# A change to a kernel

A Trainium2 kernel in Tile. Each change is traced through the code before it is run; then its result is given, and at the end why.

## The inputs

From the reference program:

~~~python
D_MODEL = 1024
BATCH = 1
SEQ = 512
DEPTH = 2
GRID_W = 64
NA_HEADS = 8
NA_HEAD_DIM = 64
NA_WIDTH = NA_HEADS * NA_HEAD_DIM
NA_ROWS = 8
NA_COLS = 16
Q_BLOCK_COLS = 16
KEY_BAND_COLS = Q_BLOCK_COLS + NA_COLS
N_COL_BLOCKS = GRID_W // Q_BLOCK_COLS
F_GROUPS = 4
F_GROUP_DIM = 128
F_WIDTH = F_GROUPS * F_GROUP_DIM
IN_COLS = 3 * NA_WIDTH + F_WIDTH + 2 * D_MODEL
D_FF = 2816
RMS_EPS = 1e-6
kernel_name = "hybrid_na_fnet_macaron_encoder"
_drawn_inputs = setup_inputs
def setup_inputs(seed: int = 0) -> dict:
    key = jax.random.key(seed)
    ks = jax.random.split(key, 20)
    L, D, F = DEPTH, D_MODEL, D_FF
    def w(k, shape, fan_in, mult=1.0):
        return jax.random.normal(k, shape, jnp.float32) * (mult * fan_in ** -0.5)
    def gain(k, shape):
        return 1.0 + 0.05 * jax.random.normal(k, shape, jnp.float32)
    return {
        "x": jax.random.normal(ks[0], (BATCH, SEQ, D), jnp.float32),
        "ffn1_norm": gain(ks[1], (L, D)),
        "ffn1_w_in": w(ks[2], (L, D, 2 * F), D),
        "ffn1_w_out": w(ks[3], (L, F, D), F),
        "mix_norm": gain(ks[4], (L, D)),
        "mix_w_in": w(ks[5], (L, D, IN_COLS), D),
        "mix_gate_bias": 0.1 * jax.random.normal(ks[6], (L, 2, D), jnp.float32),
        "na_rpb": 0.5 * jax.random.normal(ks[7], (L, NA_HEADS, 2 * NA_ROWS - 1, 2 * NA_COLS - 1), jnp.float32),
        "na_w_out": w(ks[8], (L, NA_WIDTH, D), NA_WIDTH),
        "f_w_out": w(ks[9], (L, F_WIDTH, D), F_WIDTH),
        "mix_w_o": w(ks[10], (L, D, D), D),
        "ffn2_norm": gain(ks[11], (L, D)),
        "ffn2_w_in": w(ks[12], (L, D, 2 * F), D),
        "ffn2_w_out": w(ks[13], (L, F, D), F),
        "final_norm": gain(ks[14], (D,)),
    }
def setup_inputs(seed=0):
    import zlib
    import numpy as np
    out = dict(_drawn_inputs(seed))
    spreads = {}
    factors = {'mix_gate_bias': 2.792}
    for name, (base, spread) in spreads.items():
        noise = np.random.default_rng([zlib.crc32(name.encode()), seed]).standard_normal(out[name].shape)
        drawn = base * np.exp(spread * noise) if base else spread * noise
        out[name] = __import__('jax').numpy.asarray(drawn.astype(out[name].dtype))
    for name, factor in factors.items():
        out[name] = (out[name] * factor).astype(out[name].dtype)
    return out
~~~

## The kernel

This version passes the check below. Parts that the changes do not touch are left out, as marked.

~~~python
from contextlib import ExitStack, nullcontext
import numpy as np
import concourse.bass as bass
import concourse.tile as tile
from concourse import mybir
from concourse._compat import with_exitstack
F32 = mybir.dt.float32
F32R = mybir.dt.float32r
BF16 = mybir.dt.bfloat16
I32 = mybir.dt.int32
AF = mybir.ActivationFunctionType
ALU = mybir.AluOpType
AX = mybir.AxisListType
P = 128
D = 1024
T = 512
L = 2
DT = D // P
# ... lines 19 to 21 left out
ROWS, GW, CB = 8, 64, 8
NH, DH = 8, 64
EPS = 1e-6
NEG = -1.0e30
# ... lines 26 to 37 stand in the diff
CHUNK = (((0, 1, 10), (2, 3, 4, 5), (6, 7, 8, 9)), ((11, 12, 13), (14, 15, 16, 17), (18, 19, 20, 21)))
PLACE = {f: (h, c, i) for h in range(2) for c in range(3) for i, f in enumerate(CHUNK[h][c])}
def _granules():
    names, at = [], {}
    def put(*key):
        at[key] = len(names)
# ... lines 44 to 80 left out
):
    nc = tc.nc
    V, S, G, PE = nc.vector, nc.scalar, nc.gpsimd, nc.tensor
    cp = ctx.enter_context(tc.tile_pool(name="cp", bufs=1))
    sp = ctx.enter_context(tc.tile_pool(name="sp", bufs=1))
    np_ = ctx.enter_context(tc.tile_pool(name="np", bufs=1))
    wp = ctx.enter_context(tc.tile_pool(name="wp", bufs=1))
# ... lines 88 to 91 left out
    def nm(s):
        uid[0] += 1
        return f"{s}_{uid[0]}"
    def slot(dt=F32, s="k", shape=(4, 256)):
        return kp.tile([P, *shape], dt, tag="k", name=nm(s), bufs=23)
    def hilo(s):
        t = slot(F32R, s, (2, T))
        return t[:, 0, :], t[:, 1, :]
    def bank(s="ps"):
        return pp.tile([P, T], F32, tag="ps", name=nm(s))
# ... lines 102 to 107 left out
    ones = cp.tile([P, 1], F32, tag="ones", name="ones")
# ... lines 109 to 113 left out
    for _ in range(WARM):
        PE.matmul(pw, warm[:, 0:P], warm, start=True, stop=True)
    class Raw:
        def __init__(self, key, n=1024, plus=None):
            self.key, self.n, self.plus, self.t = key, n, plus, None
        def load(self, parts=1):
            if self.t is None:
                self.t = raw_pool[0](self.n)
                for c in range(0, self.n, self.n // parts):
                    cs = slice(c, c + self.n // parts)
                    nc.sync.dma_start(out=self.t[:, cs], in_=wst[GRAN_AT[self.key]][:, cs])
                if self.plus:
                    G.dma_start(out=self.t, in_=wst[GRAN_AT[self.plus]][:, 0 : self.n], accum_op=ALU.add)
    class Item:
        def __init__(self, raw, add=None, neg=False, stage=0, parts=1, pieces=1, then=None, op=ALU.add, kept=False):
# ... lines 129 to 134 left out
        def prep(self):
            n = self.raw.n
            if self.kept:
                hi, lo = slot(F32R, "whi", (1024,))[:, 0:n], slot(F32R, "wlo", (1024,))[:, 0:n]
            else:
                hi = wp.tile([P, 1024], F32R, tag="whi", name=nm("whi"), bufs=3)[:, 0:n]
                lo = wp.tile([P, 1024], F32R, tag="wlo", name=nm("wlo"), bufs=3)[:, 0:n]
            t = self.raw.t
            if self.add:
                V.tensor_tensor(t, t, self.add.t, self.op)
            if self.neg:
                S.activation(hi, t, AF.Copy, scale=-1.0)
                V.scalar_tensor_tensor(lo, t, -1.0, hi.bitcast(F32), ALU.mult, ALU.subtract)
            else:
                for c in range(0, n, n // self.parts):
                    cs = slice(c, c + n // self.parts)
                    self.last = split(hi[:, cs], lo[:, cs], t[:, cs])
            if self.then:
                G.dma_start(out=t, in_=wst[GRAN_AT[self.then]][:, 0:n], accum_op=ALU.add)
            self.out = (hi, lo)
    def stage_items():
        items, st = [], 0
        def add(*a, **k):
            items.append(Item(*a, stage=st, **k))
        def strassen(s, name, idx, sizes, order, dma=False):
            r = {}
            for q, q2 in (("a", None), ("b", None), ("c", "a"), ("d", "c")):
                r[q] = [
                    Raw((s, name(q), idx, g), n, q2 and (s, name(q2), idx, g)) for g, n in enumerate(sizes)
                ]
            d2 = [Raw((s, name("d"), idx, g), n) for g, n in enumerate(sizes)]
            for m in order:
                for g in range(len(sizes)):
                    a, b, c, d = [r[q][g] for q in "abcd"]
                    if m == 1:
                        add(a, neg=True)
                    elif m == 2:
                        add(b)
                    elif m == 3:
                        add(d, None if dma else b)
                    elif m == 4:
                        add(d2[g])
                    elif m == 5:
                        add(d, then=a.key if dma else None)
                    elif m == 6:
                        add(d, None if dma else a, then=b.key if dma else None)
                    else:
                        add(c)
        def out_sizes(c):
            return (1024, 512) if c == 0 else (1024, 1024)
        def ffn(s):
            first = not items
            for g in range(4):
                add(Raw((s, "cl", g)), parts=2 if first and g < 2 else 1, pieces=2 if first and g == 0 else 1)
            for j in range(NB):
                order = (1, 2, 5, 6, 7, 3, 4) if s == (0, 1) and j == 0 else (1, 5, 6, 2, 7, 3, 4)
                strassen(s, lambda q: q, j, (1024, 1024), order)
            for order in ((1,), (2,), (5, 6, 7, 3), (4,)):
                for c in range(3):
                    strassen(s, lambda q: "o" + q, c, out_sizes(c), order)
        for l in range(L):
            ffn((l, 1))
# ... lines 197 to 204 stand in the diff
                add(Raw((s, "um", g)), Raw((s, "un", g)), op=ALU.subtract)
            for g in range(8):
                add(Raw((s, "qk", g)))
# ... lines 208 to 218 stand in the diff
            ffn((l, 2))
        return items
    class Stream:
# ... lines 222 to 225 left out
        def fetch(self, to):
            n = len(self.items)
            while self.loaded < min(to, n) and self.items[self.loaded].stage <= self.stage:
                self.items[self.loaded].load()
                self.loaded += 1
        def prep(self, to):
            n = len(self.items)
            while self.prepped < min(to, n) and self.items[self.prepped].stage <= self.stage:
                self.fetch(self.prepped + FETCH)
                self.items[self.prepped].prep()
                self.prepped += 1
        def enter(self, stage):
            self.stage = stage
            self.fetch(self.prepped + FETCH)
        def finish_stage(self):
            self.prep(len(self.items))
        def next(self):
            self.prep(self.pos + 1 + AHEAD)
            it = self.items[self.pos]
            self.pos += 1
            return it.out
    ws = Stream()
    raw_pool = [None]
    def mm3(ps, lh, ll, rh, rl, start, stop, again=False):
        PE.matmul(ps, lh, rh, start=start, stop=False, skip_group_check=again)
        PE.matmul(ps, lh, rl, start=False, stop=False, skip_group_check=again)
        PE.matmul(ps, ll, rh, start=False, stop=stop, skip_group_check=again)
    def split(hi, lo, src, scale=None):
        if scale is None:
            S.activation(hi, src, AF.Copy)
            return V.tensor_tensor(lo, src, hi.bitcast(F32), ALU.subtract)
        S.activation(hi, src, AF.Copy, scale=scale)
        return V.scalar_tensor_tensor(lo, src, scale, hi.bitcast(F32), ALU.mult, ALU.subtract)
    def small(s, n=8):
        return sp.tile([P, 8], F32, tag=s, name=nm(s), bufs=2)[:, 0:n]
# ... lines 261 to 265 left out
        for _ in range(3):
# ... lines 267 to 272 left out
    class Norm:
# ... lines 274 to 283 left out
        def squares(self, i, j, bs=(0, 1)):
            for tb in [2 * j + b for b in bs]:
                junk = sp.tile([P, T], BF16, tag="junk", name=nm("junk"), bufs=2)
                k = 4 * i + tb
                S.activation(junk, x[:, tb, i * T : (i + 1) * T], AF.Square, accum_out=self.ssq[:, k : k + 1])
# ... lines 289 to 292 left out
        def given(self, i, k, src):
# ... lines 294 to 296 left out
            for j in range(2):
                if (i, j) not in self.raw:
                    self.raw[i, j] = slot(F32, "xr")
                V.tensor_scalar(self.raw[i, j][:, k, :], src[:, j * 256 : (j + 1) * 256], g, None, ALU.mult)
        def later(self, *quads):
            self.due += quads
        def settle(self):
# ... lines 304 to 309 stand in the diff
            raw = self.raw[i, j] = slot(F32, "xr")
            for k2 in range(2):
                tr = bank("tr").rearrange("p (a b) -> p a b", a=2)
                for k in range(2):
                    d = (4 * i + 2 * k2 + k) * P
                    for b in range(2):
                        src = self.xn[2 * j + b] if self.mix else x[:, 2 * j + b, :]
                        PE.transpose(tr[:, k, b * P : (b + 1) * P], src[:, d : d + P], ident)
# ... lines 318 to 333 stand in the diff
        def inverse(self, tb):
            a, b = self.ssq[:, tb : tb + 1], self.ssq[:, 4 + tb : 5 + tb]
            e, f = small("e", 1), small("ef", 1)
            V.tensor_scalar(e, a, 1.0 / D, EPS, ALU.mult, ALU.add)
# ... lines 338 to 349 left out
        def roots(self, a, n):
            ms, self.r, t = small("ms", n), small("r", n), small("rt", n)
            V.tensor_tensor(ms, self.ssq[:, a : a + n], self.ssq[:, 4 + a : 4 + a + n], ALU.add)
            yield
            V.tensor_scalar(ms, ms, 1.0 / D, EPS, ALU.mult, ALU.add)
            yield
            yield from rsqrt(ms, self.r, t)
# ... lines 357 to 360 left out
    def product(ps, acts, kts, start, stop=True, again=False, hook=None, by_block=False):
        h, l, off = acts
        i = 0
        if by_block:
            w = [ws.next() for _ in range((len(kts) + 1) // 2)]
            for b in range(2):
                for i, kt in enumerate(kts):
                    c, z = slice(off + b * P, off + (b + 1) * P), slice(i % 2 * T, (i % 2 + 1) * T)
# ... lines 369 to 374 stand in the diff
            n = min(2, len(kts) - i)
            wh = wh.rearrange("p (a b) -> p a b", b=T)
            wl = wl.rearrange("p (a b) -> p a b", b=T)
            for b in range(2):
                for k in range(n):
                    c = slice(off + b * P, off + (b + 1) * P)
                    lh, ll = h[:, kts[i + k], c], l[:, kts[i + k], c]
# ... lines 382 to 388 left out
    def product_T(ps, acts, start, again=False):
# ... lines 390 to 404 left out
    def parts(src, s):
        h, l = slot(F32R, s + "h"), slot(F32R, s + "l")
        split(h, l, src)
        return h, l, 0
# ... lines 409 to 417 left out
    def stage_ffn(norm, nxt, late):
        hx, lx = norm.h, norm.l
        at = {}
# ... lines 421 to 451 left out
        raw = norm.raw
# ... lines 453 to 458 left out
        first = norm.idx == 0
        if not first:
            norm.rstd()
        with tc.manual_schedule(engines={mybir.EngineType.DVE, mybir.EngineType.Activation}) if first else nullcontext():
# ... lines 463 to 478 left out
        acts = {
            1: (hx[0], lx[0], 0), 2: (hx[1], lx[1], 0), 3: (hx[1], lx[1], 256), 4: (hx[0], lx[0], 256),
            5: t1, 6: t2, 7: t3,
        }
# ... lines 483 to 517 left out
        def update(ps, i, j, sign, bs=(0, 1)):
            for b in bs:
                v = x[:, 2 * j + b, i * T : (i + 1) * T]
                V.scalar_tensor_tensor(v, ps[b], 0.5 * sign, v, ALU.mult, ALU.add)
# ... lines 522 to 533 left out
        made = {}
        def make(i):
            if i < len(steps) and i not in made:
                m, c, f = steps[i]
                made[i] = hl(f(), c, f"c{m}")
# ... lines 539 to 551 left out
        for jb in range(NB):
# ... lines 553 to 581 left out
            if jb == NB - 1:
                make(0)
                make(1)
# ... lines 585 to 602 stand in the diff
            )
            if i == 0:
                settle_at()
# ... lines 606 to 613 stand in the diff
            if i == 6 and not late and not nxt.mix:
                nxt.quad(0, 0)
            if m == 4 and c == 1:
                update(ps[1], 1, 0, 1)
# ... lines 618 to 641 left out
            elif late:
# ... lines 643 to 645 left out
                ):
# ... lines 647 to 673 left out
                    for _ in chain[1]:
                        pass
                    scaled(nxt, 1, 0)
                    whole(nxt, 1, 1)
# ... lines 678 to 685 stand in the diff
        c = slice(0, D) if i is None else slice(i * T, (i + 1) * T)
        return ob[tb][:, c], x[:, tb, c], gf[0][:, c], out[:, tb, c]
    def gained(tb, i):
        if tb not in ob:
            ob[tb] = slot(F32, "o", (D,))
        o_, v, g, _ = half(tb, i)
        V.tensor_tensor(o_, v, g, ALU.mult)
    def scaled(norm, tb, i=None):
        o_, _, _, to = half(tb, i)
        S.activation(o_, o_, AF.Copy, scale=norm.inv[tb])
        (S if i is not None else nc.sync).dma_start(out=to, in_=o_)
    def whole(norm, tb, i):
        o_, v, g, to = half(tb, i)
# ... lines 699 to 704 stand in the diff
        dfs = mp.tile([P, 2, 2, KC + HALF], F32R, tag="dft", name=nm("dft"), bufs=1)
        fc = mp.tile([P, C_N], F32R, tag="fc", name=nm("fc"), bufs=1)
        hx, lx = norm.h, norm.l
        xs = [(norm.h[i][:, k, :], norm.l[i][:, k, :]) for i in range(2) for k in range(4)]
# ... lines 709 to 712 left out
        def proj_T():
            ps = bank()
            wh, wl = ws.next()
            for kt in range(DT):
# ... lines 717 to 773 stand in the diff
            for g, kts in enumerate(UK):
                wh, wl = [z.rearrange("p (a b) -> p a b", b=UC) for z in ws.next()]
                for n, kt in enumerate(kts):
                    i, k = divmod(kt, 4)
                    for b in range(2):
                        c = slice(b * P, (b + 1) * P)
                        mm3(
                            ps[b][:, 0:UC], hp[i][0][:, k, c], hp[i][1][:, k, c], wh[:, n, :], wl[:, n, :],
                            kt == 0, kt == DT - 1,
# ... lines 783 to 788 stand in the diff
            V.tensor_tensor(t[32:34, 0:UC], px[0:2, 0:UC], t[0:2, 0:UC].bitcast(F32), ALU.subtract)
            ux.append(t)
            for b in range(2):
                t = slot(F32R, "ue", (2, UC))
# ... lines 793 to 795 left out
            for g in range(2):
                wh, wl = [z.rearrange("p (a b) -> p a b", b=HALF) for z in ws.next()]
                for b in range(2):
                    c = slice(b * P, (b + 1) * P)
                    for k in range(4):
                        mm3(
                            ps[b][:, 0:HALF], hm[g][0][:, k, c], hm[g][1][:, k, c], wh[:, k, :], wl[:, k, :],
                            g == 0 and k == 0, g == 1 and k == 3,
                        )
            for b in range(2):
                t = slot(F32R, "uo", (2, HALF))
                split(t[:, 0, :], t[:, 1, :], ps[b][:, 0:HALF])
                uo.append(t)
        ce, co, cx, pf, qf, p64 = [], [], [], [], [], []
        def low_rows(ps, s, lows, highs=()):
            t = tmp(F32R, s=s)
            G.memset(t.bitcast(F32), 0.0)
            for z in (0, *highs):
                S.activation(t[z : z + 4, 0:KC], ps[0:4, 0:KC], AF.Copy)
            V.tensor_tensor(t[lows : lows + 4, 0:KC], ps[0:4, 0:KC], t[0:4, 0:KC].bitcast(F32), ALU.subtract)
            return t
        def four_pos():
            alt = fc[0:34, C_K : C_K + KC]
            for gp in range(3):
                cs = slice(gp * P, (gp + 1) * P) if gp < 2 else slice(HALF, UC)
                ps = bank()
                to = ps[0 : cs.stop - cs.start, 0:KC]
# ... lines 823 to 840 left out
        def four_ch():
# ... lines 842 to 846 left out
            PE.matmul(px[0:4, 0:KC], fc[0:36, C_X4 : C_X4 + 4], cx[0][0:36, 0:KC], start=False, stop=True)
            p64.append(low_rows(px, "p64", 64, (32,)))
            for gp in range(2):
                ps = bank()
                to = ps[:, 0:KC]
                mm3(to, fc[:, C_COS : C_COS + P], fc[:, C_COS + P : C_COS + 2 * P], ce[gp][:, 0, :], ce[gp][:, 1, :], True, False)
                PE.matmul(to, fc[0:36, C_X + gp * P : C_X + gp * P + P], cx[0][0:36, 0:KC], start=False, stop=True)
                t = slot(F32R, "pf", (2, KC))
                split(t[:, 0, :], t[:, 1, :], to)
                pf.append(t)
                ps = bank()
                to = ps[:, 0:HALF]
                mm3(to, fc[:, C_SIN : C_SIN + P], fc[:, C_SIN + P : C_SIN + 2 * P], co[gp][:, 0, :], co[gp][:, 1, :], True, True)
                t = slot(F32R, "qf", (2, HALF))
                split(t[:, 0, :], t[:, 1, :], to)
# ... lines 862 to 876 stand in the diff
            (qh, ql), (kh, kl) = q[hp], k[hp]
            ps = [bank(), bank()]
            for jj in range(2):
                j = 2 * pr + jj
                ks = slice(BAND[j] * 64, BAND[j] * 64 + 256)
                qs = slice(j * P, (j + 1) * P)
                for i, (a, b) in enumerate(((qh, kh), (qh, kl), (ql, kh))):
                    for e in range(2):
                        r = slice(64 * e, 64 * e + 64)
                        PE.matmul(
                            ps[e][:, jj * 256 : (jj + 1) * 256], a[r, qs], b[r, ks], start=i == 0, stop=i == 2
                        )
            s_ = [tmp(s="s"), tmp(s="s")]
# ... lines 890 to 912 stand in the diff
            for jj in range(2):
                pt = bank()
                for e in range(2):
# ... lines 916 to 920 left out
                hi, lo = hilo("p")
# ... lines 922 to 924 left out
        def att_out(i, p_):
            hp, pr = divmod(i, 2)
# ... lines 927 to 940 left out
        def att_step(i):
            if 0 <= i - 2 < 8:
                att_out(i - 2, pt_.pop(i - 2))
            if 0 <= i - 1 < 8:
                pt_[i - 1] = att_trans(sc.pop(i - 1))
            if i < 8:
                sc[i] = att_scores(i)
        fs, ns = {}, {}
        def f_fill():
            w64 = slot(F32R, "w64", (1024,))
            G.memset(w64.bitcast(F32), 0.0)
            r64 = slot(F32, "r64", (1024,))
            nc.sync.dma_start(out=r64[0:4], in_=wst[GRAN_AT[(l, 0), "fx", 0]][0:4])
            for z in (0, 64):
                S.activation(w64[z : z + 4], r64[0:4], AF.Copy)
            V.tensor_tensor(w64[32:36], r64[0:4], w64[0:4].bitcast(F32), ALU.subtract)
            for i in range(2):
                (eh, el), (oh, ol) = ws.next(), ws.next()
                for cb in range(4):
                    if cb % 2 == 0:
                        fs[i, cb // 2] = slot(F32, "fs", (2, T))
                    pe, po = bank(), bank()
                    for gp in range(2):
                        c = slice(gp * T + cb * P, gp * T + cb * P + P)
                        mm3(pe[:, 0:KC], eh[:, c], el[:, c], pf[gp][:, 0, :], pf[gp][:, 1, :], gp == 0, False)
# ... lines 966 to 977 left out
        def n_rows(w, cb):
            ps = bank()
            for kt, (h_, l_) in enumerate(o):
                wh, wl = w[kt // 2]
                c = slice(kt % 2 * T + cb * P, kt % 2 * T + cb * P + P)
                mm3(ps, wh[:, c], wl[:, c], h_, l_, kt == 0, kt == 3)
            return ps
        def fill_n(i, w):
            for cb in range(4):
# ... lines 987 to 993 stand in the diff
                        to[:, cb, :], src[cb // 2][:, cb % 2 * 256 : cb % 2 * 256 + 256], AF.Tanh,
                        scale=0.5, bias=gb[:, l, which, 4 * i + cb : 4 * i + cb + 1],
                    )
                return to
            def arg(src, which):
                t = src.rearrange("p a (b c) -> p (a b) c", b=2)
                return tanh(t, [src[:, 0, :], src[:, 1, :]], which)
            def gated(t, y, j):
# ... lines 1002 to 1008 stand in the diff
            def with_f(t, j):
                gated(t, fs, j)
                gf[j] = t
                both(j)
            def with_n(t, j):
                if (i, 0) in ns:
# ... lines 1015 to 1021 stand in the diff
                    s1 = snap(pa)
                elif m == 5:
                    pb = pair("B")
                    product_T(pb, acts[5], True)
                    sb = snap(pb)
                elif m == 6:
                    product_T(pa, acts[6], False, again=True)
                    s2 = snap(pa)
                elif m == 2:
# ... lines 1031 to 1037 stand in the diff
                    with_f(arg(sb, 1), 1)
                elif m == 3:
                    product_T(pb, acts[3], False, again=True)
                    less(pb, s2)
                    with_n(arg(s2, 0), 1)
                else:
                    product_T(pa, acts[4], False, again=True)
# ... lines 1045 to 1051 stand in the diff
                for j in (1, 0):
                    g = ga[j][:, cb, :]
# ... lines 1054 to 1065 stand in the diff
            for z in range(2):
                src = bass.AP(
                    tensor=vd.tensor, offset=vd.offset + (b + z) * 8 * 2 * T,
                    ap=[[GW * 2 * T, ROWS], [2 * T, 8], [1, 2 * T]],
                )
                nc.sync.dma_start(out=t[64 * z : 64 * z + 64].bitcast(F32), in_=src.bitcast(F32))
# ... lines 1072 to 1096 stand in the diff
            for z in range(2):
                V.tensor_tensor(t[z], p[z], q[z], ALU.subtract)
                yield t
# ... lines 1100 to 1105 left out
        def low(h, src, s):
            l_ = slot(F32R, s + "l")
            V.tensor_tensor(l_, src, h.bitcast(F32), ALU.subtract)
            return h, l_, 0
        with tc.manual_schedule(engines={mybir.EngineType.DVE, mybir.EngineType.Activation}):
# ... lines 1111 to 1119 left out
            next(third)
            acts[6] = low(h2, t12, "t2")
            t3, _ = next(third)
# ... lines 1123 to 1135 stand in the diff
        merge(1, ga1, gf1, w)
        m10, m11 = ga1
        pa = pair("wA")
# ... lines 1139 to 1152 left out
        product(pa, a6, K4, False, again=True)
        put(pa, 0, 1, -1)
        a4 = combo(m10, m10, m00, ALU.subtract, "m4")
        product(pa, a7, K4, False, again=True)
# ... lines 1157 to 1159 left out
        product(pb, a3, K4, False, again=True)
        put(pb, 0, 1, 1)
        nxt.squares(0, 1)
        product(pa, a4, K4, False, again=True, hook=lambda: nxt.quad(0, 1))
        put(pa, 1, 0, 1)
        nxt.squares(1, 0)
        nxt.later((1, 1), (1, 0))
    def put(ps, i, j, sign):
# ... lines 1168 to 1173 stand in the diff
        return scope_pool[0].tile([P, 1024], F32, tag="raw", name=nm("raw"), bufs=9)[:, 0:n]
    def mix_raw(n):
        return slot(F32, "raw", (1024,))[:, 0:n]
    scope_pool = [None]
    def swap_pools(kind, fetch=True):
        if scope[0]:
            scope[0].close()
        scope[0] = ExitStack()
        name = nm("stage")
# ... lines 1183 to 1191 stand in the diff
    S.dma_start(out=gb, in_=gbias)
    V.tensor_single_scalar(gb, gb, 0.5, ALU.mult)
    swap_pools(0, False)
    norm = Norm(0)
    with tc.manual_schedule(engines={mybir.EngineType.SP}):
        for kts in ((0,), (1,), (2, 3), (4, 5), (6, 7)):
            src = slot(F32, "xt", (2, T))[:, 0 : len(kts), :]
# ... lines 1199 to 1208 left out
        nxt = Norm(3 * l + 1)
        stage_ffn(norm, nxt, False)
        norm, nxt = nxt, Norm(3 * l + 2)
        stage_mixer(l, norm, nxt)
        norm, nxt = nxt, Norm(3 * l + 3)
        stage_ffn(norm, nxt, l == L - 1)
        norm = nxt
# ... lines 1216 to 1248 left out
        _, v, u, ga, gf = np.split(wi, [1024, 1536, 2048, 3072], axis=1)
# ... lines 1250 to 1254 left out
        first, last = ug[..., 0:64], np.zeros((DT, P, 4, 64), np.float32)
# ... lines 1256 to 1267 left out
        first, last = wf[:, 0:64], np.zeros((4, 64, D), np.float32)
# ... lines 1269 to 1291 left out
    hi = _round12(a)
# ... lines 1293 to 1299 left out
    dft = np.stack(_pair(full)).reshape(2, 2, P, KC + HALF).transpose(0, 2, 1, 3)
# ... lines 1301 to 1304 left out
    for at, f in ((C_COS, np.cos), (C_SIN, np.sin)):
# ... lines 1306 to 1309 left out
        gp, a = divmod(g, 2)
# ... lines 1311 to 1316 left out
    return np.ascontiguousarray(dft), four, np.eye(P, dtype=np.float32)
# ... lines 1318 to 1325 left out
        ws = np.clip(qc - 8, 0, 48)
# ... lines 1327 to 1344 left out
    dft, four, ident = _constants()
# ... lines 1346 to 1355 left out
~~~

## The check

Each version is built for the chip and then run in the instruction-level simulator with its race detector on. The run must end, and the outputs must be finite and agree with the reference within bounds. A version can fail by a data race, a semaphore race, a deadlock, NaN or inf, wrong values, a read of memory that it has not written, or a refusal by the build. The simulator fills memory that was never written with NaN and refuses most reads of bytes that still belong to an earlier tile. Tile gives a tile its slot at its first write; tiles of one tag take their slots in the order in which the code first writes them, while other ready work may be reordered; a deadlock over slots is found when the kernel is built.

## Change 1, to the kernel above

~~~diff
--- before.py
+++ after.py
@@ -26,12 +26,14 @@
 WARM = 9
 AHEAD = 2
 ORDER = (1, 5, 2, 6, 7, 3, 4)
+ORDER_0 = (1, 2, 5, 6, 7, 3, 4)
 FETCH = 8
 BAND = (0, 1, 3, 4)
 HALF = T // 2
 KC = HALF + 2
 UC = HALF + 4
 UK = ((0, 1, 2), (3, 4, 5), (6, 7))
+VG = (2, 3, 0, 1)
 C_COS, C_SIN, C_ALT, C_X, C_X4, C_K = 0, 256, 512, 520, 776, 780
 C_N = C_K + KC
 NB = 5
@@ -197,8 +199,8 @@
             st += 1
             s = (l, 0)
             two = (1024, 1024)
-            for g in range(4):
-                add(Raw((s, "v", g)), kept=True)
+            for g in VG:
+                add(Raw((s, "v", g)), kept=g == VG[0])
             for g in range(3):
                 add(Raw((s, "up", g), UC * len(UK[g]), (s, "uq", g)))
             for g in range(2):
@@ -208,11 +210,12 @@
             for i in range(2):
                 add(Raw((s, "fp", i), 1024, (s, "fq", i)))
                 add(Raw((s, "fp", i)), Raw((s, "fq", i)), op=ALU.subtract)
-            st += 1
+            strassen(s, lambda q: "g" + q, 0, two, ORDER_0[0:2], True)
             for g in range(2):
                 add(Raw((s, "n", 0, g)))
-            for i in range(2):
-                strassen(s, lambda q: "g" + q, i, two, ORDER, True)
+            st += 1
+            strassen(s, lambda q: "g" + q, 0, two, ORDER_0[2:], True)
+            strassen(s, lambda q: "g" + q, 1, two, ORDER, True)
             for g in range(2):
                 add(Raw((s, "n", 1, g)))
             strassen(s, lambda q: "w" + q, 0, two, ORDER, True)
@@ -304,6 +307,9 @@
             while self.due:
                 self.quad(*self.due.pop(0))
         def quad(self, i, j):
+            for _ in self.quad_steps(i, j, True):
+                pass
+        def quad_steps(self, i, j, whole=False):
             self.tiles(i)
             js = slice(j * 256, (j + 1) * 256)
             hq, lq = self.h[i][:, :, js], self.l[i][:, :, js]
@@ -318,16 +324,22 @@
                 for k in range(2):
                     kt = 2 * k2 + k
                     S.activation(raw[:, kt, :], tr[:, k, :], AF.Copy, scale=self.gain(4 * i + kt))
-            split(hq, lq, raw)
-        def scale(self, j):
-            with tc.high_priority():
-                for _ in self.roots(2 * j, 2):
-                    pass
+            yield
+            if whole:
+                split(hq, lq, raw)
+                return
+            S.activation(hq, raw, AF.Copy)
+            yield
+            V.tensor_tensor(lq, raw, hq.bitcast(F32), ALU.subtract)
+        def scale(self, j, i, by_dve=False):
             for b in range(2):
-                t = self.xn[2 * j + b] = slot(F32, "xn", (D,))
-                for i in range(2):
-                    c = slice(i * T, (i + 1) * T)
-                    S.activation(t[:, c], x[:, 2 * j + b, c], AF.Copy, scale=self.r[:, b : b + 1])
+                if 2 * j + b not in self.xn:
+                    self.xn[2 * j + b] = slot(F32, "xn", (D,))
+                t, v = [z[:, i * T : (i + 1) * T] for z in (self.xn[2 * j + b], x[:, 2 * j + b, :])]
+                if by_dve:
+                    V.tensor_scalar(t, v, self.r[:, b : b + 1], None, ALU.mult)
+                else:
+                    S.activation(t, v, AF.Copy, scale=self.r[:, b : b + 1])
         def gain(self, kt):
             c = self.idx * DT + kt
             return gn[:, c : c + 1]
@@ -369,6 +381,8 @@
                     wh, wl = w[i // 2]
                     last = stop and i == len(kts) - 1
                     mm3(ps[b], h[:, kt, c], l[:, kt, c], wh[:, z], wl[:, z], start and i == 0, last, again)
+                if hook and b == 0:
+                    hook()
             return
         while i < len(kts):
             wh, wl = ws.next()
@@ -585,18 +599,46 @@
             product(pa, acts[4], K4, False, again=True)
             times(z1, pa, 0)
             late_at += [(z2, 1, f0, 4), (z1, 0, f0, 4)]
+        def last_part(i, to):
+            written.append(tc.manual_schedule(engines=WRITTEN))
+            written[-1].__enter__()
+            raw_pool[0] = mix_raw
+            ws.enter(ws.stage + 1)
+            n = [list(range(len(CHUNK[0][c]))) for c in range(3)]
+            def root():
+                make(i + 2)
+                for _ in nxt.roots(2, 2):
+                    pass
+            product(to, made.pop(i), n[0], False, False, True, hook=root)
+            def scaled_half():
+                for k in (1, 0):
+                    nxt.scale(1, k)
+            product(to, made.pop(i + 1), n[1], False, False, True, hook=scaled_half)
+            update(ps[1], 1, 0, 1)
+            nxt.quad(1, 1)
+            lower = []
+            def between():
+                lower.append(nxt.quad_steps(0, 1))
+                next(lower[0])
+            product(to, made.pop(i + 2), n[2], False, True, True, by_block=True, hook=between)
+            update(to, 1, 0, 1, (0,))
+            nxt.squares(1, 0, (0,))
+            next(lower[0])
+            update(to, 1, 0, 1, (1,))
+            nxt.squares(1, 0, (1,))
+            for _ in lower[0]:
+                pass
         ps = {}
         for i, (m, c, _) in enumerate(steps):
             make(i)
             if i:
                 make(i + 1)
+            if m == 4 and nxt.mix:
+                last_part(i, ps[7])
+                break
             key = {6: 1, 4: 7}.get(m, m)
             if key not in ps:
                 ps[key] = pair(f"o{key}")
-            if m == 4 and c == 0 and nxt.mix:
-                make(i + 2)
-                ws.finish_stage()
-                swap_pools(1)
             product(
                 ps[key], made.pop(i), list(range(len(CHUNK[0][c]))), c == 0 and m in (1, 2, 3, 5, 7), c == 2,
                 m in (4, 6), by_block=late and i == len(steps) - 1,
@@ -606,8 +648,6 @@
             if m == 4 and c == 0 and not late:
                 with tc.manual_schedule(engines={mybir.EngineType.DVE, mybir.EngineType.Activation}):
                     make(i + 2)
-                    if nxt.mix:
-                        nxt.scale(1)
                     nxt.quad(1, 1)
                     nxt.quad(0, 1)
             make(i + 2)
@@ -678,8 +718,7 @@
             else:
                 update(ps[7], 1, 0, 1)
                 nxt.squares(1, 0)
-                if not nxt.mix:
-                    nxt.later((1, 0))
+                nxt.later((1, 0))
     gf = [None]
     ob = {}
     def half(tb, i=None):
@@ -699,6 +738,7 @@
         V.scalar_tensor_tensor(o_, v, norm.inv[tb], g, ALU.mult, ALU.mult)
         nc.sync.dma_start(out=to, in_=o_)
     def stage_mixer(l, norm, nxt):
+        swap_pools(1)
         mp = mix_pool[0]
         def tmp(dt=F32, s="x"):
             return mp.tile([P, T], dt, tag="tmp", name=nm(s), bufs=8)
@@ -717,57 +757,64 @@
                 c = slice(kt * P, (kt + 1) * P)
                 mm3(ps, wh[:, c], wl[:, c], *xs[kt], kt == 0, kt == DT - 1)
             return ps
-        def parted(ps, s, order, **n):
-            hi, lo = hilo(s)
-            src = ps.rearrange(f"p (r b c) -> p {order}", r=ROWS, **n)
-            hv, lv = [z.rearrange(f"p ({order}) -> p {order}", r=ROWS, **n) for z in (hi, lo)]
-            split(hv, lv, src)
-            return hi, lo
         vd = dp.tile([T, 2, T], F32R, tag="vd", name=nm("vd"))
+        hp, hm, ex = [], [], []
         def proj_V():
             pss = {}
-            w = []
-            def some(cs, g):
+            w = {}
+            def some(cs, g, first, last):
                 for k, (wh, wl) in enumerate(wide(w[g])):
                     kt = 2 * g + k
                     for c in cs:
                         lh, ll = [z[:, c * P : (c + 1) * P] for z in xs[kt]]
-                        mm3(pss[c], lh, ll, wh, wl, kt == 0, kt == DT - 1)
+                        mm3(pss[c], lh, ll, wh, wl, first and k == 0, last and k == 1)
             def done(c):
                 t = slot(F32R, "v", (2, T))
                 split(t[:, 0, :], t[:, 1, :], pss[c])
                 nc.sync.dma_start(out=vd[c * P : (c + 1) * P].bitcast(F32), in_=t.bitcast(F32))
-            norm.scale(0)
+            ws.prep(ws.pos + 3)
+            for _ in norm.roots(0, 2):
+                pass
+            norm.scale(0, 0, True)
+            norm.scale(0, 1)
             pss[2], pss[3] = bank(), bank()
-            for g in range(4):
-                w.append(ws.next())
-                some((2, 3), g)
-                if g in (1, 2):
-                    norm.quad(g - 1, 0)
+            low = []
+            for n, g in enumerate(VG):
+                w[g] = ws.next()
+                some((2, 3), g, n == 0, n == 3)
+                if n >= 2:
+                    low.append(norm.quad_steps(n - 2, 0))
+                    next(low[-1])
+                    next(low[-1])
+            for z in low:
+                for _ in z:
+                    pass
+            folds = [slot(F32, "ht"), slot(F32, "ht")]
+            for i in range(2):
+                a, b, t = norm.raw[i, 0], norm.raw[i, 1], folds[i]
+                V.tensor_tensor(t[:, :, 1:HALF], a[:, :, 1:HALF], b[:, :, HALF - 1 : 0 : -1], ALU.add)
+                V.tensor_copy(t[:, :, 0:1], a[:, :, 0:1])
+                hp.append(parts(t, "hp"))
             done(2)
             done(3)
-            fold()
             pss[0], pss[1] = bank(), bank()
-            for g in range(4):
-                some((0, 1), g)
+            for n, g in enumerate(VG[::-1]):
+                some((0, 1), g, n == 0, n == 3)
+                if n == 0:
+                    for i in range(2):
+                        e = sp.tile([P, 4, 2], F32R, tag=f"ex{i}", name=nm("ex"), bufs=1)
+                        for z, src in enumerate((hx, lx)):
+                            S.activation(e[:, :, z : z + 1], src[i][:, :, HALF : HALF + 1], AF.Copy)
+                        ex.append(e)
+                if n in (0, 1):
+                    ws.prep(ws.pos + 1 + n)
+                if n > 1:
+                    a, b = norm.raw[n - 2, 0], norm.raw[n - 2, 1]
+                    V.tensor_tensor(a[:, :, 1:HALF], a[:, :, 1:HALF], b[:, :, HALF - 1 : 0 : -1], ALU.subtract)
+                    hm.append(parts(a, "hm"))
+            ws.prep(ws.pos + 3)
             done(0)
             done(1)
-        hp, hm, ex = [], [], []
-        def fold():
-            for i in range(2):
-                a, b = norm.raw[i, 0], norm.raw[i, 1]
-                e = slot(F32R, "ex", (4, 2))
-                for z, src in enumerate((hx, lx)):
-                    S.activation(e[:, :, z : z + 1], src[i][:, :, HALF : HALF + 1], AF.Copy)
-                ex.append(e)
-                t = slot(F32, "ht")
-                V.tensor_tensor(t[:, :, 1:HALF], a[:, :, 1:HALF], b[:, :, HALF - 1 : 0 : -1], ALU.add)
-                V.tensor_copy(t[:, :, 0:1], a[:, :, 0:1])
-                V.tensor_tensor(a[:, :, 1:HALF], a[:, :, 1:HALF], b[:, :, HALF - 1 : 0 : -1], ALU.subtract)
-                for src, to in ((t, hp), (a, hm)):
-                    h, l_ = slot(F32R, "hh"), slot(F32R, "hl")
-                    split(h, l_, src)
-                    to.append((h, l_))
         ue, uo, ux = [], [], []
         def proj_U():
             ps, px = pair("ue"), bank("ux")
@@ -783,6 +830,7 @@
                         )
                     PE.matmul(px[0:2, 0:UC], ex[i][:, k, :], wh[:, n, :], start=kt == 0, stop=False)
                     PE.matmul(px[0:2, 0:UC], ex[i][:, k, :], wl[:, n, :], start=False, stop=kt == DT - 1)
+            ws.prep(ws.pos + 2)
             t = tmp(F32R, s="ux")
             G.memset(t.bitcast(F32), 0.0)
             S.activation(t[0:2, 0:UC], px[0:2, 0:UC], AF.Copy)
@@ -862,15 +910,20 @@
                 qf.append(t)
         o, q, k, bms = [], {}, {}, {}
         def proj_q(hp):
-            q[hp] = parted(proj_T(), "q", "b r c", b=4)
+            q[hp] = hilo("q")
+            hv, lv = [z.rearrange("p (j r c) -> p j r c", j=4, r=ROWS) for z in q[hp]]
+            split(hv, lv, proj_T().rearrange("p (r j c) -> p j r c", r=ROWS, j=4))
         def proj_k(hp):
-            k[hp] = parted(proj_T(), "k", "b r c", b=8)
+            k[hp] = hilo("k")
+            hv, lv = [z.rearrange("p (b r c) -> p b r c", b=8, r=ROWS) for z in k[hp]]
+            split(hv, lv, proj_T().rearrange("p (r b c) -> p b r c", r=ROWS, b=8))
             o.append(hilo("o"))
         def bias_for(hp):
             bms[hp] = []
             for e in range(2):
                 res = mp.tile([P, 3, 256], F32, tag="bm", name=nm("bm"), bufs=4)
                 nc.sync.dma_start(out=res, in_=near[l, 2 * hp + e])
+                G.tensor_single_scalar(res, res, DH**0.5, ALU.mult)
                 bms[hp].append(res)
         def att_scores(i):
             hp, pr = divmod(i, 2)
@@ -890,23 +943,23 @@
             nmx = sp.tile([P, 4], F32, tag="nmx", name=nm("nmx"), bufs=4)
             sm = sp.tile([P, 4], F32, tag="sm", name=nm("sm"), bufs=4)
             rs = sp.tile([P, 4], F32, tag="rs", name=nm("rs"), bufs=4)
-            for e in range(2):
-                near_ = bms[hp][e][:, pr : pr + 2, :].rearrange("p a b -> p (a b)")
-                V.scalar_tensor_tensor(s_[e], ps[e], DH**-0.5, near_, ALU.mult, ALU.add)
-                V.tensor_reduce(
-                    nmx[:, 2 * e : 2 * e + 2], s_[e].rearrange("p (a k) -> p a k", a=2), AX.X, ALU.max, negate=True
+            quarters = [(e, jj, slice(jj * 256, (jj + 1) * 256), 2 * e + jj) for e in range(2) for jj in range(2)]
+            for e, jj, c, z in quarters:
+                V.tensor_tensor_reduce(
+                    s_[e][:, c], ps[e][:, c], bms[hp][e][:, pr + jj, :], -(DH**-0.5), 3.0e38, ALU.add, ALU.min,
+                    nmx[:, z : z + 1],
                 )
-            for e in range(2):
-                for jj in range(2):
-                    c, z = slice(jj * 256, (jj + 1) * 256), 2 * e + jj
-                    S.activation(
-                        s_[e][:, c], s_[e][:, c], AF.Exp, bias=nmx[:, z : z + 1], accum_out=sm[:, z : z + 1]
-                    )
-                V.reciprocal(rs[:, 2 * e : 2 * e + 2], sm[:, 2 * e : 2 * e + 2])
-                se = s_[e].rearrange("p (a k) -> p a k", a=2)
-                V.tensor_tensor(
-                    se, se, rs[:, 2 * e : 2 * e + 2].unsqueeze(2).to_broadcast([P, 2, 256]), ALU.mult
+            for e, jj, c, z in quarters:
+                S.activation(
+                    s_[e][:, c], s_[e][:, c], AF.Exp, scale=-1.0, bias=nmx[:, z : z + 1], accum_out=sm[:, z : z + 1]
                 )
+                if jj:
+                    V.reciprocal(rs[:, 2 * e : 2 * e + 2], sm[:, 2 * e : 2 * e + 2])
+            se = s_[0].rearrange("p (a k) -> p a k", a=2)
+            V.tensor_tensor(se, se, rs[:, 0:2].unsqueeze(2).to_broadcast([P, 2, 256]), ALU.mult)
+            for jj in range(2):
+                c = slice(jj * 256, (jj + 1) * 256)
+                S.activation(s_[1][:, c], s_[1][:, c], AF.Copy, scale=rs[:, 2 + jj : 3 + jj])
             return s_
         def att_trans(s_):
             res = []
@@ -987,7 +1040,7 @@
                 if cb % 2 == 0:
                     ns[i, cb // 2] = slot(F32, "ns", (2, T))
                 S.activation(ns[i, cb // 2][:, cb % 2, :], n_rows(w, cb), AF.Copy)
-        def gate_block(i, acts, after):
+        def gate_block(i, acts, order, after, ga, gf):
             def tanh(to, src, which):
                 for cb in range(4):
                     S.activation(
@@ -1002,7 +1055,6 @@
                 for q in range(2):
                     v = t[:, 2 * q : 2 * q + 2, :]
                     V.scalar_tensor_tensor(v, v, 1.0, y[i, q][:, :, j * 256 : (j + 1) * 256], ALU.add, ALU.mult)
-            gf, ga = [None, None], [None, None]
             def both(j):
                 if (i, 0) in ns and gf[j] is not None and ga[j] is not None:
                     V.tensor_tensor(ga[j], ga[j], gf[j], ALU.add)
@@ -1015,7 +1067,7 @@
                     gated(t, ns, j)
                 ga[j] = t
                 both(j)
-            for m in ORDER:
+            for m in order:
                 if m == 1:
                     pa = pair("A")
                     product_T(pa, acts[1], True)
@@ -1031,7 +1083,10 @@
                     pc = pair("C")
                     product_T(pc, acts[2], True)
                     less(pc, s1)
-                    with_n(arg(s1, 0), 0)
+                    t = arg(s1, 0)
+                    if i == 0:
+                        yield
+                    with_n(t, 0)
                 elif m == 7:
                     product_T(pa, acts[7], False, again=True)
                     less(pa, sb)
@@ -1045,7 +1100,7 @@
                     with_f(tanh(slot(F32, "ga"), pa, 1), 0)
                 if m in after:
                     after[m]()
-            return ga, gf
+                yield
         def merge(i, ga, gf, w):
             for cb in range(4):
                 ps = n_rows(w, cb)
@@ -1054,12 +1109,13 @@
                     V.scalar_tensor_tensor(g, g, 1.0, ps[:, j * 256 : (j + 1) * 256], ALU.add, ALU.mult)
             for j in (1, 0):
                 V.tensor_tensor(ga[j], ga[j], gf[j], ALU.add)
-        proj_V()
         for z in range(2):
             tc.keep_in_program_order(G.dma_start(out=dfs[:, z], in_=dft[z]))
         tc.keep_in_program_order(G.dma_start(out=fc, in_=four))
+        proj_V()
         bias_for(0)
         proj_U()
+        S.activation(small("rt", 1), ones, AF.Exp)
         vch = {}
         for b in range(7):
             t = vch[b] = slot(F32R, "vc", (2, T))
@@ -1072,25 +1128,38 @@
         proj_q(0)
         four_pos()
         proj_k(0)
+        proj_q(1)
+        att_step(0)
         four_ch()
-        proj_q(1)
-        for hq in range(3):
-            bias_for(hq + 1)
-            att_step(2 * hq)
-            proj_k(hq + 1)
-            att_step(2 * hq + 1)
-            if hq < 2:
-                proj_q(hq + 2)
+        bias_for(1)
+        proj_k(1)
+        att_step(1)
+        proj_q(2)
+        bias_for(2)
+        att_step(2)
+        proj_k(2)
+        att_step(3)
+        proj_q(3)
+        bias_for(3)
+        att_step(4)
+        proj_k(3)
+        att_step(5)
         f_rows = f_fill()
+        acts = {1: (hx[0], lx[0], 0), 2: (hx[1], lx[1], 0), 3: (hx[1], lx[1], 256), 4: (hx[0], lx[0], 256)}
+        ga0, gf0, ga1, gf1 = [None, None], [None, None], [None, None], [None, None]
+        block = gate_block(0, acts, ORDER_0, {6: lambda: fourth()}, ga0, gf0)
         for i, n in ((6, 3), (7, 3), (8, 2)):
             for _ in range(n):
                 next(f_rows)
+            if i == 8:
+                next(block)
             att_step(i)
         for _ in f_rows:
             pass
         swap_pools(0)
+        next(block)
         att_step(9)
-        acts = {1: (hx[0], lx[0], 0), 2: (hx[1], lx[1], 0), 3: (hx[1], lx[1], 256), 4: (hx[0], lx[0], 256)}
+        written.pop().__exit__(None, None, None)
         B = {(i, j): [z[i].bitcast(F32)[:, :, j * 256 : (j + 1) * 256] for z in (hx, lx)] for i in range(2) for j in range(2)}
         def minus(p, q, s):
             t = [slot(F32, s), slot(F32, s)]
@@ -1123,13 +1192,16 @@
             w = [ws.next(), ws.next()]
             h3 = high(t3, "t3")
             acts[7] = low(h3, t3, "t3")
-        fill_n(0, w)
         def fourth():
             V.tensor_tensor(t12, B[1, 0][0], t12, ALU.subtract)
             V.tensor_tensor(t12, t12, B[1, 0][1], ALU.add)
             split(hx[0][:, :, 256:512], lx[0][:, :, 256:512], t12)
-        m00, m01 = gate_block(0, acts, {6: fourth})[0]
-        ga1, gf1 = gate_block(1, acts, {})
+        fill_n(0, w)
+        for _ in block:
+            pass
+        m00, m01 = ga0
+        for _ in gate_block(1, acts, ORDER, {}, ga1, gf1):
+            pass
         a1 = parts(m00, "m1")
         a5 = combo(m00, m00, m01, ALU.subtract, "m5")
         w = [ws.next(), ws.next()]
@@ -1168,6 +1240,8 @@
         for b in range(2):
             v = x[:, 2 * j + b, i * T : (i + 1) * T]
             V.scalar_tensor_tensor(v, ps[b], 0.5 * sign, v, ALU.mult, ALU.add)
+    written = []
+    WRITTEN = {mybir.EngineType.DVE, mybir.EngineType.Activation, mybir.EngineType.PE}
     scope = [None]
     mix_pool = [None]
     def ffn_raw(n):
@@ -1183,9 +1257,8 @@
         scope_pool[0] = scope[0].enter_context(tc.tile_pool(name=name, bufs=1, reuse_waits="tile"))
         if kind:
             mix_pool[0] = scope_pool[0]
-            raw_pool[0] = mix_raw
-        else:
-            raw_pool[0] = ffn_raw
+            return
+        raw_pool[0] = ffn_raw
         if fetch:
             ws.enter(ws.stage + 1)
     S.dma_start(out=gn, in_=gains)
~~~

### Trace

1. Hunks in order.
   - Constants: `ORDER_0`, `VG = (2, 3, 0, 1)`.
   - `stage_items`, V granules: order 2, 3, 0, 1, and `kept` only for granule 2 (was all four). This touches tags `whi`, `wlo` (bufs=3) and `k`.
   - `stage_items`, gate granules: products 1 and 2 of block 0 and `n 0` move before `st += 1`.
   - `Norm`: `quad` becomes the generator `quad_steps`; `scale` works per half and may use DVE, without `roots`.
   - `product`: `hook` after block 0 of `by_block`.
   - `stage_ffn`: `last_part` replaces the tail, opens `manual_schedule(engines=WRITTEN)`, sets `mix_raw` and enters the mixer stage. `finish_stage` goes.
   - Mixer V/U: `swap_pools(1)` at the start, new `proj_V`, folds inlined, `ex` moved to pool `sp`, added `ws.prep` calls.
   - Attention: q/k layout inlined, bias times 8 on GpSimd, `tensor_tensor_reduce`, negated scores.
   - `gate_block` becomes a generator; the calls are reordered; `written` closes after `att_step(9)`.
   - `swap_pools(1)` no longer sets `raw_pool`.

2. Stream order around the gates. The items are m1 (2), m2 (2), `n 0` (2), then m5, m6, m7, m3, m4. The first `next(block)` at `i == 8` runs m=1. The second, after `swap_pools(0)`, runs m=2 and stops at the `yield` under `if i == 0`. Then `w = [ws.next(), ws.next()]` takes `n 0`. `for _ in block` runs with_n and the rest. Granules and consumers match. `fourth()` is behind a lambda and is called at m=6, after its `def`. This closes.

3. Attention arithmetic. The result is s = (ps + 8·bias)·(−1/8) = −score. The min over keys seeded with 3.0e38 is −max. `AF.Exp, scale=-1.0, bias=nmx` gives exp(score − max). A masked entry of −1e30 becomes −8e30 and then +1e30, which is finite and exponentiates to 0. Of the tensor inputs only `ps` is in PSUM, so the Trainium skill's limit of one PSUM tensor input for a VectorE instruction is kept. `G.tensor_single_scalar(res, ...)` works on SBUF. `rs[:, 2:4]` is written by the reciprocal at e=1, jj=1 before the Copy reads it. This closes.

4. Scale producers. `root` runs `nxt.roots(2, 2)` before `scaled_half` calls `nxt.scale(1, k)`. `norm.roots(0, 2)` precedes `norm.scale(0, 0, True)`. `self.xn` is created on the first call for each block and both halves are written before `quad_steps` reads them. This closes.

5. Weight slots through `proj_V`. Let base be the index of item v2. The four V items are base+0 = v2 (kept, in `k`), base+1 = v3, base+2 = v0, base+3 = v1. The last three use `wp.tile(... tag="whi", bufs=3)` and the same for `wlo`. Next come base+4 = up0, base+5 = up1, base+6 = up2, with no `st += 1` between, so all have the same stage. `ws.enter(ws.stage + 1)` in `last_part` has already admitted that stage.

6. Calls by hand. `next()` runs `self.prep(self.pos + 1 + AHEAD)` with AHEAD = 2, before `pos` advances.
   - Last FFN item, pos = base−1: prep to base+2, so v2 and v3 are prepared.
   - `ws.prep(ws.pos + 3)`: prep to base+3, so v0 is written. It takes a slot that an FFN weight frees.
   - n=0, pos = base: to base+3, nothing new.
   - n=1, pos = base+1: to base+4, so v1 is written. Now v3, v0 and v1 fill all three `whi` slots.
   - n=2, pos = base+2: to base+5, so up0 is prepared. This is a fourth `whi` tile.
   - n=3, pos = base+3: to base+6, so up1 is prepared, a fifth.

7. Can a slot be free at n=2? The second loop reads `w[g]` for g in `VG[::-1]` = 1, 0, 3, 2. The last readers of v1, v0 and v3 are therefore the matmuls of `some((0, 1), g)` at its trips 0, 1 and 2. None can be released before trip 0 of the second loop. `kept` is False for up0, so it cannot fall back on the `k` tag. The added `ws.prep(ws.pos + 1 + n)` at trips 0 and 1 asks for base+5 and base+6, already covered, so it does nothing. Its placement fits slots freed by v1 and v0, but `next()` has already issued the preparation earlier.

8. Does waiting for that release merely delay up0, or close a cycle? up0's first write to `whi` comes from `split`: `S.activation(hi, src, AF.Copy)`, on ACT. Is ACT free to pass it? `written[-1].__enter__()` opened a manual schedule for DVE, Activation and PE, and it ends only at `written.pop().__exit__` after `att_step(9)`. So ACT keeps code order here. On ACT after up0's hi, still at n=2, stand the activations of `norm.quad_steps(0, 0)`: the gained copies into `raw`, then `S.activation(hq, raw, AF.Copy)`.

9. What does the releasing matmul need? Trip 0 of the second loop is g=1: kt = 2, 3 with blocks 0 and 1. Its left operands are `xs[2]` and `xs[3]`, which are `norm.h[0][:, 2:4, ...]` and the matching `norm.l` at columns 0 to 255. That is exactly quadrant (0, 0), written by the `quad_steps(0, 0)` of step 8. Was it written earlier? `last_part` calls only `nxt.quad(1, 1)` and `nxt.quad_steps(0, 1)`, both with j=1. So quadrant (0, 0) comes only from the n=2 trip.

10. The cycle is: up0 `whi` write on ACT waits for the release of v1, v0 or v3; the first such release needs PE's second-loop matmuls; these need `hq` of (0, 0) from ACT; that activation stands behind up0's write in ACT's fixed order. PE cannot reorder the second loop to escape either, since the data are missing. v0 and v3 are read later still and also need j=0 columns, so any choice of slot gives the same cycle. The part of `wide` that is left out cannot alter which tile is read.

11. Does the former code show how this was avoided? It had all four V items `kept=True` in the `k` tag, so up0 and up1 found `whi` slots once the earlier FFN weights had been read. The reduction to one kept item removes that. The count of three is not contradicted by the passing kernel.

12. Remaining places. `ex` in `sp` with tags `ex0` and `ex1`, bufs=1, is read by `proj_U` and rewritten only in the next layer. `px` rows 0:2 start at partition 0. The `k` tag keeps bufs=23; its peak depends on lines left out and is not formed. `raw_pool[0] = mix_raw` is set before `ws.enter`, so mixer raws go to `k`. No earlier certain fault appears there.

13. Weighing. Values, operands and stream order hold where printed. The slot cycle in `proj_V` of the first mixer is fixed by the code order of ACT and needs no unlucky timing. It should be met while slots are assigned, at build, before any value is compared. The remaining doubt is whether the manual schedule binds ACT as strictly as its name says. The forecast is a deadlock over the `whi` slots.

Verdict before the run: it deadlocks (chance of passing: 9 in 100).

### Result

The version deadlocked.

~~~text
DeadlockException: Deadlock detected!
Tile bm_703_3687 (needed by I-3688, InstDMACopy from kernel.py::925) is waiting for a slot of tag 'bm' of pool 'stage_552' (bufs=4); all of that tag's slots are held by bm_602_3140, bm_603_3143, bm_679_3564, bm_680_3567.
Tile whi_570_2970 (needed by I-2972, InstActivation from kernel.py::258) is waiting for a slot of tag 'whi' of pool 'wp' (bufs=3); all of that tag's slots are held by whi_542_2844, whi_557_2910, whi_567_2952.
If the tiles on a line above must be live at the same time, raise bufs= for their tag or give some of them another tag.
  line 1424, in kernel: with tile.TileContext(nc) as tc:
~~~

## Trying a fix

Step 10 found this: `whi_570` is the fourth tile, v3, v0 and v1 likely holding `bufs=3`; `bm_703` waits downstream. `ws.next` must prepare no fourth tile, in `f_fill` too. ACT's fixed order also leaves `k` little room for early raws, so gate raws need a later stage and `FETCH` a lower value.

~~~diff
--- before.py
+++ after.py
@@ -28,5 +28,5 @@
 ORDER = (1, 5, 2, 6, 7, 3, 4)
 ORDER_0 = (1, 2, 5, 6, 7, 3, 4)
-FETCH = 8
+FETCH = 4
 BAND = (0, 1, 3, 4)
 HALF = T // 2
@@ -211,4 +211,5 @@
                 add(Raw((s, "fp", i), 1024, (s, "fq", i)))
                 add(Raw((s, "fp", i)), Raw((s, "fq", i)), op=ALU.subtract)
+            st += 1
             strassen(s, lambda q: "g" + q, 0, two, ORDER_0[0:2], True)
             for g in range(2):
@@ -243,6 +244,6 @@
         def finish_stage(self):
             self.prep(len(self.items))
-        def next(self):
-            self.prep(self.pos + 1 + AHEAD)
+        def next(self, ahead=AHEAD):
+            self.prep(self.pos + 1 + ahead)
             it = self.items[self.pos]
             self.pos += 1
@@ -781,5 +782,5 @@
             low = []
             for n, g in enumerate(VG):
-                w[g] = ws.next()
+                w[g] = ws.next(min(AHEAD, 3 - n))
                 some((2, 3), g, n == 0, n == 3)
                 if n >= 2:
@@ -1009,5 +1010,5 @@
             V.tensor_tensor(w64[32:36], r64[0:4], w64[0:4].bitcast(F32), ALU.subtract)
             for i in range(2):
-                (eh, el), (oh, ol) = ws.next(), ws.next()
+                (eh, el), (oh, ol) = ws.next(), ws.next(1)
                 for cb in range(4):
                     if cb % 2 == 0:
@@ -1153,4 +1154,5 @@
                 next(f_rows)
             if i == 8:
+                ws.enter(ws.stage + 1)
                 next(block)
             att_step(i)
~~~

The first loop of `proj_V` now stops at v1, and the printed `ws.prep` calls of the second loop prepare up0 and up1 after trips 0 and 1 have read v1 and v0. `f_fill` holds three `whi` tiles at most. The gate stage opens at `i == 8`, before its first weight is taken. Fewer raws should keep tag `k` within 23, though left-out lines make that count uncertain. A later slot or bank cycle under the manual order remains the main risk. Chance of passing: 46 in 100.

The patched version passed the check.

The patched version passed in the simulator and was not run on a chip. The pass confirms that the patch, which bounds the look-ahead in `proj_V`, removes the `whi` cycle and cures the fault. The lower `FETCH`, the later gate stage and `ws.next(1)` in `f_fill` were never tested alone. The need for the first two rested on a count of tag `k` over left-out lines. The need for `ws.next(1)` rested on a count of `whi` tiles: without it the second `next()` of the first trip in `f_fill` would prepare a fourth. Whether that fourth tile would close a cycle depends on left-out lines. They give up earlier raw loads, in the FFN stages too, and earlier gate weight preparation.

## Why change 1 failed

The rule is Tile's: a tile takes its slot at its first write, and the slot is free again only after the last use of the tile that holds it. ACT's fixed order turns that wait into a cycle when the last readers need work that stands behind the write. The passing kernel had `kept=True` for all four V items, so up0 and up1 had `whi` slots without waiting for the V weights.

On a chip. The build stops while the instructions are being ordered, so no program exists and nothing reaches a chip.

The trace in hindsight. The forecast was right, and by the right cause. Steps 6 to 10 decided it, and recounted they hold.

Step 3 rested on a reading of the arguments of `tensor_tensor_reduce`, which the pass of the patched version bears out. Step 12 left the peak of tag `k` unformed. The patched version lowers the demand on that tag, so its pass does not show whether the change alone would have fitted. The doubt of step 13, whether the manual schedule binds ACT, is settled as far as this cycle needs it. The `bm` line was not foreseen.

To carry over. When a change moves long-lived weights from their own slots into a rotating tag, count at each `next()` how far the look-ahead prepares. Then check whether that first write stands, on an engine with fixed order, before work that the slots' last readers need.
